# A change to a kernel

A Trainium2 kernel in raw Bass. Each change is traced through the code before it is run; then its result is given, and at the end why.

## The inputs

From the reference program:

~~~python
D_MODEL = 1024
BATCH = 1
SEQ = 512
DEPTH = 2
CTX_LEN = 256
GRID_W = 64
D_MIX = D_MODEL
W_ATTN = D_MIX // 4
W_FOURIER = D_MIX // 4
W_CONV = D_MIX // 4
W_POOL = D_MIX // 4
HEAD_DIM = 64
N_Q_HEADS = W_ATTN // HEAD_DIM
N_KV_HEADS = 2
Q_PER_KV = N_Q_HEADS // N_KV_HEADS
N_FOURIER_HEADS = 4
FOURIER_HEAD_DIM = W_FOURIER // N_FOURIER_HEADS
CONV_WIDTH = 31
POOL_WINDOWS = (2, 4, 8, 16)
POOL_GROUP = W_POOL // len(POOL_WINDOWS)
D_FF = -(-(8 * D_MODEL) // (3 * 256)) * 256
ROPE_THETA = 10000.0
Q_BLOCK = 128
EPS = 1e-6
ATTN_SCALE = HEAD_DIM ** -0.5
OFF_Q = 0
OFF_K = OFF_Q + N_Q_HEADS * HEAD_DIM
OFF_V = OFF_K + N_KV_HEADS * HEAD_DIM
OFF_F = OFF_V + N_KV_HEADS * HEAD_DIM
OFF_C = OFF_F + W_FOURIER
OFF_P = OFF_C + 2 * W_CONV
D_IN = OFF_P + W_POOL
RET_HEADS = 8
RET_DK = 64
RET_DV = 128
RET_CHUNK = 128
CONV_W = 1024
CONV_K = 3
MLA_HEADS = 8
MLA_NOPE = 128
MLA_ROPE = 64
MLA_DV = 128
Q_LORA = 384
KV_LORA = 256
ATTN_BLOCK = 128
ROPE_BASE = 10000.0
def setup_inputs(seed=0):
    out = dict(first_inputs(seed))
    for name, value in second_inputs(seed + 1).items():
        if name != "x":
            out[name + "_2"] = value
    return out
def setup_inputs(seed=0):
    import zlib
    import numpy as np
    out = dict(_drawn_inputs(seed))
    spreads = {}
    factors = {'g_norm1': 3.294,
     'q_norm_g': 8.0,
     'k_norm_g': 8.0,
     'conv_dw_b': 4.54,
     'conv_ln_g': 6.771,
     'conv_ln_b': 6.039,
     'pool_scale': 5.072,
     'post_norm_2': 3.716,
     'even_conv_b_2': 30.727,
     'ret_gn_2': 6.412,
     'q_a_norm_2': 8.0,
     'kv_a_norm_2': 4.925}
    for name, (base, spread) in spreads.items():
        noise = np.random.default_rng([zlib.crc32(name.encode()), seed]).standard_normal(out[name].shape)
        drawn = base * np.exp(spread * noise) if base else spread * noise
        out[name] = __import__('jax').numpy.asarray(drawn.astype(out[name].dtype))
    for name, factor in factors.items():
        out[name] = (out[name] * factor).astype(out[name].dtype)
    return out
~~~

## The kernel

This version passes the check below. Parts that the changes do not touch are left out, as marked.

~~~python
from contextlib import ExitStack
import numpy as np
import concourse.bass as bass
from concourse import mybir
F32 = mybir.dt.float32
F32R = mybir.dt.float32r
BF16 = mybir.dt.bfloat16
I32 = mybir.dt.int32
ALU = mybir.AluOpType
ACT = mybir.ActivationFunctionType
AX = mybir.AxisListType
P = 128
NX, NC = 512, 256
NT = NX + NC
DC = 8
# ... lines 16 to 20 left out
SBUF_END = 229312
# ... lines 22 to 33 left out
        self.name, self.kc, self.n, self.j0, self.at = name, kc, n, j0, at
# ... lines 35 to 49 left out
GEMM = {g.name: g for g in GEMMS}
# ... lines 51 to 59 left out
NTH = plain_count()
def units_of(q):
    at = [0, 4, 9, 15, 20]
# ... lines 63 to 84 left out
BANK, RANK = bank_table()
# ... lines 86 to 100 left out
    at = []
# ... lines 102 to 113 left out
def mod_loads():
# ... lines 115 to 117 left out
        before = mod_before(k)
# ... lines 119 to 126 left out
        else:
            at = MOD_AT[before - MOD_WOUT][0] + 4
        at = max([at, *out])
        out.setdefault(at, []).append(k)
# ... lines 131 to 137 stand in the diff
    order = panels[:4]
    for i in range(5):
        order += [("mod", MOD_PE + i), panels[4 + i]]
    cut = GEMM["wout0"].j0 + 2
    return order + panels[9:cut] + [("mod", k) for k in range(MOD_PE + 5, MOD_RING)] + panels[cut:]
NPANEL = sum(g.n for g in GEMMS)
KC_OF = [g.kc for g in GEMMS for _ in range(g.n)]
# ... lines 145 to 150 left out
    at = 0
# ... lines 152 to 166 left out
    at = 0
# ... lines 168 to 222 left out
RET_STEPS = [((0, 0, 512),), ((1, 512, 384), (3, 896, 128)), ((2, 1024, 256),)]
QK_ORDER = (0, 4, 1, 5, 2, 6, 3, 7)
# ... lines 225 to 228 left out
OPS, _at = {}, 0
for _name, _n in (("win0", 8), ("mix0", mix_ops(0)), ("fin00", 8), ("win1", 8), ("mix1", mix_ops(1)),
                  ("fin10", 8), ("eqk", 8), ("eg", 8), ("econv", 8), ("oin", 8), ("latent", 5), ("attn", 8), ("end", 0)):
    OPS[_name] = _at
    _at += _n
def build_program(nc, d):
    stack = ExitStack()
    with stack:
        base = nc.sbuf_base
        top = [(base + 63) // 64 * 64]
        def at(name, shape, dt, offset):
            return nc.alloc_sbuf_tensor_at(name, [P, shape], dt, offset=offset)
        def sb(name, width, dt=F32):
            t = at(name, width, dt, top[0])
            top[0] += (width * 4 + 63) // 64 * 64
            return t
        X = sb("resid", DC * NT)[:, :].rearrange("p (c t) -> p c t", c=DC)
        scratch_hi = top[0]
        XH = sb("operand_hi", DC * NT, F32R)[:, :].rearrange("p (c t) -> p c t", c=DC)
        scratch_lo = top[0]
        XL = sb("operand_lo", DC * NT, F32R)[:, :].rearrange("p (c t) -> p c t", c=DC)
        ring = [sb(f"ring{s}", DC * P) for s in range(RING)]
        whi = [sb(f"whi{s}", DC * P, F32R) for s in range(2)]
        wlo = [sb(f"wlo{s}", DC * P, F32R) for s in range(2)]
        par = sb("par", NPAR)
        con = sb("con", NCON)
        cosT, sinT = sb("cosT", NX), sb("sinT", NX)
        rope_tables = top[0] - 2 * NX * 4
        afac = sb("afac", 32)
# ... lines 258 to 263 stand in the diff
        def pa(name):
            a, w = PAR[name]
            return par[:, a:a + w]
# ... lines 267 to 288 left out
        zone = top[0] = max(top[0], region + 24 * NX * 4)
        W = [sb(f"work{s}", NT) for s in range(8)]
# ... lines 291 to 311 left out
        fsilu, fh = (at(f"ffn_{x}", NT, F32, top[0] - (2 - s) * NT * 4) for s, x in enumerate(("silu", "h")))
# ... lines 313 to 323 left out
        QK = sb("ret_qk", 8 * NX)[:, :].rearrange("p (c t) -> p c t", c=8)
        VE = sb("ret_v", 4 * 1024)[:, :].rearrange("p (b f) -> p b f", b=4)
        RT = sb("ret_r", 8 * NX)[:, :].rearrange("p (c t) -> p c t", c=8)
# ... lines 327 to 329 left out
        assert zone >= top[0]
        decay = [RT[:, 4 + s, :] for s in range(4)]
        scT = [at(f"scoresT{s}", 1280, F32, SBUF_END - 10 * DC * P + 5 * DC * P * s) for s in range(2)]
# ... lines 333 to 338 stand in the diff
            return t[:, 0:NX].rearrange("p (a t) -> p a t", a=2)
        phase()
        QN = sb("q_nope", 8 * NX)[:, :].rearrange("p (c t) -> p c t", c=8)
        KN = sb("k_nope", 8 * NX)[:, :].rearrange("p (c t) -> p c t", c=8)
        VO = sb("v_lat", 4 * 1024)[:, :].rearrange("p (b f) -> p b f", b=4)
        SG = sb("silu_gate", 8 * NX)[:, :].rearrange("p (c t) -> p c t", c=8)
        QR = X[:, :, NX:NT]
# ... lines 346 to 351 left out
        LKH, LKL = (at(f"latent_kv_{x}", 2 * NX, F32R, SBUF_END - 8 * DC * P + x_at * 4)[:, :].rearrange("p (c t) -> p c t", c=2)
# ... lines 353 to 355 left out
        WY = [at(f"work_out{s}", NX, F32, region + (8 + s) * NX * 4) for s in range(8)]
        gain = at("gain_rows", DC * P, F32, rope_tables)
        endD = top[0]
# ... lines 359 to 365 stand in the diff
            s, b = (i + (q > 0)) % 4, GEMM["fin00"].j0 % 2
            return w[b if s < 2 else 1 - b][:, 512 * (s % 2):512 * (s % 2) + 512]
        def whi_of(j):
# ... lines 369 to 373 left out
        F, S = ps("prod0", 1024), ps("prod1", 2048)
        G = [F, S[:, 0:1024]]
        M0, M1, MM = S[:, 1024:2048], ps("misc1", 512), ps("misc2", 512)
        UB4 = M0[:, 0:HN], M0[:, 512:512 + HN], M1[:, 0:HN], MM[:, 0:HN]
        def sem(name):
            return stack.enter_context(nc.semaphore(name))
        ring_landed = [sem(f"ring_landed{s}") for s in range(RING)]
        panel_done = sem("panel_done")
        bank_free = [sem("bank_free0"), sem("bank_free1")]
# ... lines 383 to 398 left out
        square_ready, square_added = sem("square_ready"), sem("square_added")
        t_ready, operand, operand_lo, odd_lo = sem("t_ready"), sem("operand"), sem("operand_lo"), sem("odd_lo")
        resid_ready = sem("resid_ready")
        conv_tick, dve_step, act_step = sem("conv_tick"), sem("dve_step"), sem("act_step")
        ft_ready, ft_copied, dft_landed, dft_used, fy_copied = (
            sem("ft_ready"), sem("ft_copied"), [sem(f"dft_landed{s}") for s in range(6)], sem("dft_used"), sem("fy_copied"))
        pair_scores, pair_negmax, pair_exp, pair_probs, pair_turned, pair_copied, pair_weighed = (
            sem("pair_scores"), sem("pair_negmax"), sem("pair_exp"), sem("pair_probs"), sem("pair_turned"), sem("pair_copied"),
            sem("pair_weighed"))
        mp_ready, rb_ready, turned, turn_copied = sem("mp_ready"), sem("rb_ready"), sem("turned"), sem("turn_copied")
        qk_normed, rot_ready, rope_done = sem("qk_normed"), sem("rot_ready"), sem("rope_done")
        scores_ready, negmax_ready, exp_done = sem("scores_ready"), sem("negmax_ready"), sem("exp_done")
        probs_ready, probsT_ready, probsT_copied, pv_done = (
            sem("probs_ready"), sem("probsT_ready"), sem("probsT_copied"), sem("pv_done"))
        ln_sum, ln_centered, ln_scaled, ln_act, pool_ready = (
            sem("ln_sum"), sem("ln_centered"), sem("ln_scaled"), sem("ln_act"), sem("pool_ready"))
# ... lines 415 to 420 stand in the diff
            sem("token_square"), sem("token_bias"), sem("token_root"), sem("token_out"))
        def landed(eng, what):
            r = PLACE[what]
            eng.wait_ge(ring_landed[r % RING], 16 * (r // RING + 1))
        def freed(eng, j):
            eng.wait_ge(bank_free[BANK[j]], RANK[j])
# ... lines 427 to 432 left out
        def ret_bank(step, a):
            return (M0[:, 512:1024], MM[:, 0:512])[a] if step == 1 else (F[:, 512:1024], S[:, 512:1024])[a]
# ... lines 435 to 440 left out
        def _(sp):
# ... lines 442 to 525 left out
        def _(pool):
# ... lines 527 to 557 left out
        def _(pe):
            n = dict(sq=0, inst=0, rope=0, turn=0, added=0, direct=0, spread=0, fy=0)
            def panel(name, p, high, low, width, first, stop, order=range(DC), ready=None):
# ... lines 561 to 566 left out
                for i in range(first, stop):
# ... lines 568 to 571 left out
                    segs = [s for s in SEGS if s[0] < width]
# ... lines 573 to 578 left out
            def big(name, high, low, width, ready=0, after=None, hidden=None, begin=0, panels=None):
                g = GEMM[name]
                def first_ready(k):
                    if name in MODULATED and k % 2:
                        pe.wait_ge(odd_lo, DC // 2 * MODULATED.index(name) + k // 2 + 1)
                    elif hidden is not None:
                        pe.wait_ge(h_lo, hidden + k + 1)
                    else:
                        wait(pe, operand_lo, ready + k + 1)
                two = name in TWO_FIRST and begin == 0
                for i in range(g.kc + 1 if two else 0):
                    for p in range(2):
                        if 0 <= i - p < g.kc:
                            panel(name, p, high, low, width(p) if callable(width) else width, i - p, i - p + 1, ready=first_ready)
                for p in range(2 if two and after is not None else 0):
                    after(p)
                for p in range(2 if two else begin, g.n if panels is None else panels):
                    panel(name, p, high, low, width(p) if callable(width) else width, 0, g.kc, ready=None if p else first_ready)
                    if after is not None:
                        after(p)
            xh, xl = (lambda k: XH[:, k, :]), (lambda k: XL[:, k, :])
# ... lines 600 to 630 left out
            def sum_squares(nchunks, width, sq_tiles, by_head=False, total=None, out=None, gap=0):
                out = MM if out is None else out
                h, nb = (2, width // P) if by_head else (1, width // P)
                sel = co("half") if by_head else ones[:, 0:1]
                wait(pe, sd_ready, n["inst"])
                if total is not None:
                    n["added"] += DC - 1
                    pe.wait_ge(square_added, n["added"])
                for c in range(nchunks):
                    if total is None:
                        n["direct"] += 1
                        pe.wait_ge(sq_ready, n["direct"])
                    square = sq_tiles[n["sq"] % 2] if total is None else total
                    for tb in range(nb):
                        t = tb * P + (gap if tb > 3 else 0)
                        mm = pe.matmul(out[:, h * tb:h * tb + h], square[:, t:t + P], sel,
                                       start=(c == 0 and tb == 0), stop=(c == nchunks - 1 and tb == nb - 1),
                                       skip_group_check=True)
                    mm.then_inc(sq_used, 1)
                    n["sq"] += 1
                n["inst"] += 1
# ... lines 652 to 654 left out
            def spread_roots(width, sq_tiles, free=None):
                pe.wait_ge(rs_ready, n["spread"] + 1)
                if free is not None:
                    free()
                r = sq_tiles[2 + n["spread"] % 2]
                for tb in range(width // P):
                    mm = pe.transpose(M0[:, tb * P:(tb + 1) * P], r[:, tb * P:(tb + 1) * P], ident)
                mm.then_inc(rb_ready, 1)
                n["spread"] += 1
            def rms(nchunks, width, sq_tiles, by_head=False, free=None, total=None):
                wait(pe, rope_done, n["rope"])
                wait(pe, ret_copied, 8 if n["rope"] > 8 else 0)
                keep_busy(4 if total is not None else 0)
                sum_squares(nchunks, width, sq_tiles, by_head, total)
                keep_busy(3)
                spread_roots(width, sq_tiles, free)
                keep_busy(5 if width == NX else 8)
# ... lines 672 to 748 left out
            def mixers(l):
                width, segs = tok(l)
# ... lines 751 to 766 left out
                def between(i, c):
                    for step in BETWEEN[l].get((i, c), []):
                        kind = step[0]
                        if kind == "panel":
                            _, p, first, stop = step
# ... lines 772 to 784 left out
                        elif kind == "dft":
                            _, s, a, tb = step
                            t0, tn = segs[s]
# ... lines 788 to 823 left out
                        elif kind == "wf":
                            _, m, b = step
# ... lines 826 to 828 left out
                        elif kind == "pointwise":
                            _, m, b = step
# ... lines 831 to 833 left out
                        elif kind == "pool":
                            _, m, b = step
                            pe.wait_ge(pool_ready, 2 * (l + 1))
                            product(kind, m, b, lambda k: wpl[:, m, :], lambda k, s: pp[:, m, PP_AT[s]:PP_AT[s] + segs[s][1]], 1)
                def scores(i):
                    h, q0, nq, k0, nk = pairs[i]
                    wait(pe, pair_exp, 2 * (before + i))
                    for qb in range(nq):
                        for c0 in range(0, nk, NX):
                            cn = min(NX, nk - c0)
# ... lines 844 to 872 left out
                def wout(p, first, stop):
                    def ready(k):
# ... lines 875 to 950 left out
            for l in range(2):
                width, segs = tok(l)
                if l == 1:
                    rms(1, NT, W, total=fh)
                def qk_norm(p, l=l):
                    if 2 <= p - 3 <= 5:
                        sum_squares(1, win_width(l, p - 1), W, True)
                    if 2 <= p - 4 <= 5:
                        spread_roots(win_width(l, p - 2), W, lambda: wait(pe, qk_normed, 4 * l + p - 6))
# ... lines 960 to 968 left out
                big(f"wout{l}", xh, xl, width, begin=2)
                rms(1, width, W, total=W[1])
                for q in range(4):
                    if l or q == 0:
                        big(f"fin{l}{q}", xh, xl, width, ready=OPS[f"fin{l}0"], panels=None if l else PLAIN_FIRST)
# ... lines 974 to 980 stand in the diff
            def rotate_chunk(p):
                if 0 <= p < 8:
                    freed(pe, GEMM["eqk"].j0 + p)
                    rotate(QK[:, QK_ORDER[p], :], co("perm2"))
            def ret_scores_step(pair, step):
                if step == 0:
                    pe.wait_ge(rope_done, 8 + 2 * pair + 2)
                wait(pe, ret_masked, 3 * pair - (1 if step == 1 else 0) if step < 2 else 3 * pair + 1)
                if step == 1 and pair == 0:
                    pe.wait_ge(sd_ready, n["inst"])
# ... lines 991 to 997 left out
            def ret_weigh(h):
# ... lines 999 to 1002 left out
                    pe.wait_ge(rope_done, 16)
                steps = [s for step in RET_STEPS for s in step]
                for q, (jb, c0, cn) in enumerate(steps):
# ... lines 1006 to 1013 stand in the diff
                    if p:
                        ret_weigh(p - 2)
                    ret_scores_step(p // 2, 0)
# ... lines 1017 to 1021 left out
                if p == 7:
                    pe.wait_ge(ret_masked, 11)
                    sum_squares(1, NX, W)
            def eg_after(p):
                if p == 0:
                    turn_value("ev", last("ev"), 0)
                if p < 2:
                    ret_weigh(6 + p)
# ... lines 1030 to 1036 stand in the diff
            big("econv", xh, xl, NX)
            big("eout1", lambda k: MH[:, k, :], lambda k: ML[:, k, :], NX, ready=OPS["econv"])
            rms(1, NX, W, total=W[1])
            rms(DC, NX, W, free=lambda: pe.wait_ge(resid_ready, DC))
            big("oin", xh, xl, NX, ready=OPS["oin"])
            def latent_norm(p):
# ... lines 1043 to 1046 left out
                elif p == 3:
                    spread_roots(NX, WL, lambda: pe.wait_ge(t_ready, 4 * DC + 8 + 8 + 3))
# ... lines 1049 to 1073 left out
            big("ov", lambda k: LKH[:, k, :], lambda k: LKL[:, k, :], NX,
                after=lambda p: turn_value("ov", GEMM["ov"].j0 + p - 1) if p else None)
# ... lines 1076 to 1079 left out
        def _(act):
            n = dict(sq=0, added=0, inst=0, mp=0, t=0, turn=0, fy=0)
            eps = co("eps")
            def high(j):
                if j < NPANEL and j not in HALVED:
                    w = KC_OF[j] * P
                    landed(act, ("panel", j))
                    nc.scalar.activation(whi_of(j)[:, 0:w], ring[PLACE["panel", j] % RING][:, 0:w], ACT.Copy).then_inc(hi_ready, 1)
            def stage(name, evac=None, after=None, norm_follows=False, panels=None):
                g = GEMM[name]
                for p in panels or range(g.n):
                    j, b = g.j0 + p, BANK[g.j0 + p]
                    act.wait_ge(panel_done, NTH[j])
                    if evac is not None:
                        evac(p, G[b], bank_free[b])
                    if norm_follows and p >= g.n - 2:
                        after(p)
                        if p == g.n - 2:
                            high(j + 2)
                    else:
                        if j + 2 not in THIRD:
                            high(j + 2)
                        if after is not None:
                            after(p)
# ... lines 1104 to 1122 left out
            def halves(q):
                a, b, c, d = UB4
                first, count = units_of(q)[0], 7 * len(units_of(q))
                fout = GEMM[f"fout0{q}"].j0
                free = max(i for i in range(count) if (i + (q > 0)) % 4 < 2)
# ... lines 1128 to 1166 left out
            def rms(sources, width, Wt, ready):
                for c, src in enumerate(sources):
                    ready(c)
                    wait(act, sq_used, n["sq"] - 1)
                    nc.scalar.activation(Wt[n["sq"] % 2][:, 0:width], src, ACT.Square).then_inc(sq_ready, 1)
                    n["sq"] += 1
# ... lines 1173 to 1179 left out
            def root(width, dim, heads=1, source=None, load=False):
                source = MM if source is None else source
                if load:
                    nc.scalar.activation(scrap[:, 0:1], eps, ACT.Sqrt)
                act.wait_ge(sq_used, n["sq"])
                wait(act, rs_ready, n["inst"] - 1)
                k, a = heads * width // P, 12 * (n["inst"] % 2)
                nc.scalar.activation(rootT[:, a:a + k], source[:, 0:k], ACT.Sqrt, bias=eps,
                                     scale=1.0 / dim).then_inc(sd_ready, 1)
                n["inst"] += 1
# ... lines 1190 to 1234 left out
            def normed_high(dst, k, Wt):
                for c in range(k):
                    act.wait_ge(t_ready, n["t"] + 1)
                    n["t"] += 1
                    nc.scalar.activation(dst[:, c, 0:NX], Wt[6 + c % 2][:, 0:NX], ACT.Copy).then_inc(operand, 1)
# ... lines 1240 to 1289 left out
            def mixers(l, win_out):
                width, segs = tok(l)
                pairs, ends, nb, fb, before = pairs1(l), pair_ends(l), width // P, 6 * l, 10 * l
                wide = ACC_W if l == 0 else NX
                def between(i, c):
                    for step in BETWEEN[l].get((i, c), []):
# ... lines 1296 to 1303 left out
                        elif kind == "dft" and step[3] in (3, 5):
                            _, s, a, _ = step
                            t0, tn = segs[s]
# ... lines 1307 to 1319 left out
                        elif kind in ("wf", "pointwise", "pool"):
                            _, m, b = step
# ... lines 1322 to 1324 left out
                def exps(i):
                    _, _, nq, _, nk = pairs[i]
# ... lines 1327 to 1365 left out
            for l in range(2):
                width, segs = tok(l)
# ... lines 1368 to 1403 left out
                def chunk_square(c, g, width, tile, total):
                    square(c, X[:, c, 0:width], width, tile, total, lambda c: freed(act, g.j0 + c))
# ... lines 1406 to 1411 left out
                for q in range(4):
# ... lines 1413 to 1435 left out
                    if l or q == 0:
                        stage(g.name, silu, hidden_high, panels=None if l else range(PLAIN_FIRST))
                    if l == 0:
                        halves(q)
                    def next_weights(p, q=q):
                        if p == 6:
                            half_weights(q + 1, 0)
# ... lines 1443 to 1456 stand in the diff
                for h in (2 * pair, 2 * pair + 1):
                    act.dma_start(decay[h % 4], d["decay"][h]).then_inc(decay_landed[h % 4], 16)
            def by_token(dst, p, half=None):
                act.wait_ge(turned, n["turn"] + 1)
                half = 512 * (n["turn"] % 2) if half is None else half
                nc.scalar.activation(dst[:, :, p * P:(p + 1) * P], M0[:, half:half + 512].rearrange("p (b f) -> p b f", b=4),
                                     ACT.Copy).then_inc(turn_copied, 1)
                n["turn"] += 1
            def value_out(name, tiles):
                return lambda p, src, free: nc.scalar.activation(tiles[(GEMM[name].j0 + p) % 2][:, 0:NX], src[:, 0:NX],
                                                                 ACT.Copy).then_inc(free, 1)
            def head_copy(h):
# ... lines 1469 to 1471 left out
                nc.scalar.activation(RT[:, h, :], M1[:, 0:NX], ACT.Copy).then_inc(ret_copied, 1)
            def head_square(h):
                rms([RT[:, h, :]], NX, W, lambda _: act.wait_ge(ret_copied, h + 1))
            def ev_after(p):
# ... lines 1476 to 1483 left out
                    head_square(0)
                elif p == 7:
                    root(NX, 128)
# ... lines 1487 to 1498 stand in the diff
                if p < 2:
                    head_copy(6 + p)
                if p + 1 < 8:
                    root(NX, 128)
                if p + 2 < 8:
                    head_square(p + 2)
                act.wait_ge(t_ready, n["t"] + 1)
                n["t"] += 1
                nc.scalar.activation(MH[:, p, :], W[6 + p % 2][:, 0:NX], ACT.Copy).then_inc(operand, 1)
            stage("eg", eg_out, eg_norm)
            stage("eout0")
# ... lines 1510 to 1517 stand in the diff
                    nc.scalar.activation(MH[:, p // 4, :], ce_z[:, 0:NX], ACT.Copy).then_inc(operand, 1)
            stage("econv", ce_out, ce_high)
            n["t"] += 8
            stage("eout1", None, lambda p: square(p, Y[:, p, :], NX, W[0], W[1], lambda c: freed(act, GEMM["eout1"].j0 + c)), True)
            root(NX, 1024, load=True)
            high(GEMM["oin"].j0 + 1)
            rms([X[:, c, 0:NX] for c in range(DC)], NX, W, lambda c: act.wait_ge(resid_ready, c + 1))
# ... lines 1525 to 1527 left out
            def oin_out(p, src, free):
                nc.scalar.activation(LAT[:, p, :] if p < 5 else kr[:, 0:NX], src[:, 0:NX], ACT.Copy).then_inc(free, 1)
# ... lines 1530 to 1571 left out
            for b in range(4):
# ... lines 1573 to 1575 left out
                nc.scalar.activation(stat[:, 12 + b:13 + b], stat[:, 4 + b:5 + b], ACT.Sqrt, bias=stat[:, 8 + b:9 + b],
                                     scale=1.0 / 1024).then_inc(token_root, 1)
        @block.vector
        def _(dve):
            n = dict(inst=0, step=0, rope=0, squared=0, added=0, spread=0, op=0, conv=0, tap=0)
            def link(ins):
                n["step"] += 1
                ins.then_inc(dve_step, 1)
                dve.wait_ge(dve_step, n["step"])
# ... lines 1585 to 1597 left out
                nc.vector.tensor_copy(Wt[2 + n["inst"] % 2][:, 0:width].rearrange("p (k f) -> p k f", k=k),
                                      r.unsqueeze(2).broadcast_to([P, k, P // heads])).then_inc(rs_ready, 1)
# ... lines 1600 to 1610 left out
            def invert(width, Wt):
                invert_roots(width, Wt)
                return inverted(width)
            def low_operand(dst, src, hi, scale=None):
                dve.wait_ge(operand, n["op"] + 1)
                if scale is None:
                    ins = nc.vector.tensor_tensor(dst, src, hi.bitcast(F32), ALU.subtract)
                else:
                    ins = nc.vector.scalar_tensor_tensor(dst, src, scale, hi.bitcast(F32), ALU.mult, ALU.subtract)
                ins.then_inc(operand_lo, 1)
                n["op"] += 1
# ... lines 1622 to 1628 left out
            def first_norm():
                def low(c):
                    dve.wait_ge(operand, c + 1)
                    for s, (t0, tn) in enumerate(SEGS):
                        ins = nc.vector.scalar_tensor_tensor(XL[:, c, t0:t0 + tn], W[4 + c % 4][:, t0:t0 + tn],
                                                             pa("mod0")[:, 2 * c + s:2 * c + s + 1],
                                                             XH[:, c, t0:t0 + tn].bitcast(F32), ALU.add, ALU.subtract)
                    ins.then_inc(operand_lo, 1)
                invert_roots(NT, W)
                for c in range(DC):
# ... lines 1639 to 1643 left out
                    for s, (t0, tn) in enumerate(SEGS):
                        ins = nc.vector.scalar_tensor_tensor(W[4 + c % 4][:, t0:t0 + tn], X[:, c, t0:t0 + tn],
# ... lines 1646 to 1653 left out
            def norm_mod(l, which, width):
# ... lines 1655 to 1658 left out
                def low(c):
                    dve.wait_ge(operand, ops + c + 1)
                    for s, (t0, tn) in enumerate(ws):
                        m = 2 * ((24 if which else 0) + c) + s
                        ins = nc.vector.scalar_tensor_tensor(XL[:, c, t0:t0 + tn], unsplit(name, c)[:, t0:t0 + tn],
                                                             pa(f"mod{l}")[:, m:m + 1],
                                                             XH[:, c, t0:t0 + tn].bitcast(F32), ALU.add, ALU.subtract)
                    ins.then_inc(operand_lo, 2)
                for c in range(DC):
# ... lines 1668 to 1671 left out
                    for s, (t0, tn) in enumerate(ws):
                        a = 16 * which + 8 * s + c
                        ins = nc.vector.scalar_tensor_tensor(unsplit(name, c)[:, t0:t0 + tn], X[:, c, t0:t0 + tn], afac[:, a:a + 1],
# ... lines 1675 to 1679 left out
            def norm_plain(sources, gain, Wt, high, low):
                r = invert(NX, Wt)
                for c in range(len(sources) + 1):
                    if c < len(sources):
                        if c >= 2:
                            dve.wait_ge(operand_lo, n["op"])
                        nc.vector.scalar_tensor_tensor(Wt[6 + c % 2][:, 0:NX], sources[c], gain[:, c:c + 1], r,
                                                       ALU.mult, ALU.mult).then_inc(t_ready, 1)
                    if c:
                        low_operand(low[:, c - 1, 0:NX], Wt[6 + (c - 1) % 2][:, 0:NX], high[:, c - 1, 0:NX])
            def norm_post(Yt, gain, Wt):
                r = invert(NX, Wt)
                for c in range(DC):
# ... lines 1693 to 1704 stand in the diff
                for s in conditions:
                    col = par[:, PAR["mod0"][0] + 2 * k + s:PAR["mod0"][0] + 2 * k + s + 1]
                    nc.vector.tensor_tensor_reduce((junk, w)[s][:, 0:DC * P], w[:, 0:DC * P], silu_c[:, 1024 * s:1024 * (s + 1)],
# ... lines 1708 to 1726 left out
            def modulation(l, which):
                m3 = pa(f"mod{l}").rearrange("p (m s) -> p m s", s=2)
                for s in range(2):
                    ins = nc.vector.scalar_tensor_tensor(afac[:, 16 * which + 8 * s:16 * which + 8 * s + 8],
# ... lines 1731 to 1742 stand in the diff
                    for s, (t0, tn) in enumerate(segs):
                        col = 2 * (m0 + p) + s
                        ins = nc.vector.scalar_tensor_tensor(X[:, p, t0:t0 + tn], G[b][:, t0:t0 + tn],
                                                             pa(f"mod{l}")[:, col:col + 1],
                                                             X[:, p, t0:t0 + tn], ALU.mult, ALU.add)
                    ins.then_inc(bank_free[b], 1)
                    if after is not None:
# ... lines 1750 to 1755 stand in the diff
                A, B, one, two = UA, UB, slice(0, HN), slice(HN, NT)
                for k, (o, x, y) in enumerate(((A[:, :, one], A[:, :, two], A[:, :, one]), (A[:, :, two], B[:, :, two], A[:, :, two]),
                                               (B[:, :, two], B[:, :, two], A[:, :, one]), (B[:, :, one], B[:, :, one], B[:, :, two]))):
# ... lines 1759 to 1767 left out
            def weight_sums(q, u):
                A11, _, A21, A22 = raw(q, u)
# ... lines 1770 to 1776 left out
            def last_weight_sum(q, u):
                _, A12, _, _ = raw(q, u)
# ... lines 1779 to 1781 left out
            def sum_low(q, i):
                u, idx = units_of(q)[0] + i // 7, i % 7
                _, A12, A21, _ = raw(q, u)
# ... lines 1785 to 1842 left out
            def attention():
                def tops(i):
                    nk, s = P * (units2[i][1] + 1), 2 * (i % 4)
                    dve.wait_ge(scores_ready, i + 1)
                    for a in range(2):
                        diag = unit_bank(i, a)[:, nk - P:nk]
                        ins = nc.vector.tensor_tensor(diag, diag, co("mask"), ALU.add)
# ... lines 1850 to 1882 left out
            def mixers(l, beside, behind):
                width, segs = tok(l)
                pairs, ends, before = pairs1(l), pair_ends(l), 10 * l
                wide = ACC_W if l == 0 else NX
                def between(i, c):
                    for step in BETWEEN[l].get((i, c), []):
# ... lines 1889 to 1903 left out
                        elif kind in ("wf", "pointwise", "pool"):
                            _, m, b = step
# ... lines 1906 to 1908 left out
                def tops(i):
                    _, _, nq, _, nk = pairs[i]
# ... lines 1911 to 1916 left out
                def norms(i):
                    _, _, nq, _, nk = pairs[i]
# ... lines 1919 to 1952 left out
            for l in range(2):
                width, segs = tok(l)
# ... lines 1955 to 2025 left out
                def pooling(c, part, g=g, segs=segs):
# ... lines 2027 to 2041 left out
                    for s, (t0, tn) in enumerate(segs):
                        a = PP_AT[s]
                        for side, q in enumerate((a, a + tn - 8)):
                            tab = co("edge")[:, 16 * c + 8 * side:16 * c + 8 * side + 8]
                            ins = nc.vector.tensor_tensor(pB[:, q:q + 8], pB[:, q:q + 8], tab, ALU.mult)
                    link(ins)
                    for s, (t0, tn) in enumerate(segs):
                        a = PP_AT[s]
                        ins = nc.vector.scalar_tensor_tensor(pp[:, c, a:a + tn], pB[:, a:a + tn], co("invw")[:, c:c + 1],
# ... lines 2051 to 2078 left out
                for q in range(4):
# ... lines 2080 to 2106 left out
                    def beside_fout(p, l=l, q=q):
                        if l == 0 and q < 3 and p == 6:
                            weight_sums(q + 1, units_of(q + 1)[0])
                        elif l == 0 and q < 3 and p == 7:
# ... lines 2111 to 2127 stand in the diff
                    for a in range(2):
# ... lines 2129 to 2138 stand in the diff
                nc.vector.scalar_tensor_tensor(RT[:, h, :], RT[:, h, :], pa("gn")[:, h:h + 1], r, ALU.mult,
                                               ALU.mult).then_inc(ret_normed, 1)
# ... lines 2141 to 2151 stand in the diff
                    dve.wait_ge(turn_copied, 10)
                nc.vector.tensor_tensor(W[6 + p % 2][:, 0:NX], W[4 + p % 2][:, 0:NX], RT[:, p, :], ALU.mult).then_inc(t_ready, 1)
                low_operand(ML[:, p, :], W[6 + p % 2][:, 0:NX], MH[:, p, :])
            g = GEMM["eout0"]
            for p in range(8):
                j, b = g.j0 + p, BANK[g.j0 + p]
                dve.wait_ge(panel_done, NTH[j])
                nc.vector.tensor_copy(Y[:, p, :], G[b][:, 0:NX]).then_inc(bank_free[b], 1)
            g = GEMM["econv"]
            ops, cwa, cba = OPS["econv"], PAR["cw"][0], PAR["cb"][0]
            link(nc.vector.memset(ce_u[:, 0:2], 0.0))
# ... lines 2163 to 2173 stand in the diff
                    freed(dve, j)
                    w = [par[:, 3 * i + cwa + t:3 * i + cwa + t + 1] for t in range(3)]
# ... lines 2176 to 2190 stand in the diff
            freed(dve, last("eout0"))
            freed(dve, last("eout0") - 1)
            for p in range(8):
                j, b = g.j0 + p, BANK[g.j0 + p]
                dve.wait_ge(panel_done, NTH[j])
                nc.vector.tensor_tensor(Y[:, p, :], G[b][:, 0:NX], Y[:, p, :], ALU.add).then_inc(bank_free[b], 1)
# ... lines 2197 to 2377 left out
~~~

## The check

Each version is built for the chip and then run in the instruction-level simulator with its race detector on. The run must end, and the outputs must be finite and agree with the reference within bounds. A version can fail by a data race, a semaphore race, a deadlock, NaN or inf, wrong values, a read of memory that it has not written, or a refusal by the build. The simulator fills memory that was never written with NaN and refuses most reads of bytes that still belong to an earlier tile.

## Change 1, to the kernel above

~~~diff
--- before.py
+++ after.py
@@ -131,7 +131,7 @@
     assert sum(out.values(), []) == sorted(sum(out.values(), [])) and list(out) == sorted(out)
     return out
 MOD_LOADS = mod_loads()
-TWO_FIRST = ("win0", "fin00", "win1", "fin10", "eqk", "oin")
+TWO_FIRST = ("win0", "fin00", "win1", "fin10", "oin")
 THIRD = {GEMM[name].j0 + 2: name for name in TWO_FIRST}
 def ring_order():
     panels = [("panel", j) for g in GEMMS for j in range(g.j0, g.j0 + g.n)]
@@ -258,6 +258,7 @@
         stat = sb("stat", 32)
         rootT = sb("rootT", 24)
         scrap = sb("scrap", 1)
+        rcol = sb("root_col", 4)
         top[0] += (scratch_hi - top[0]) % 512
         region = top[0]
         silu_c = at("silu_c", 2 * DC * P, F32, SBUF_END - 8 * DC * P)
@@ -333,6 +334,8 @@
         ce_c, ce_u, ce_y, ce_s, ce_z = (at(n, NX + 2, F32, zone + i * 2112)
                                         for i, n in enumerate(("ce_c", "ce_u", "ce_y", "ce_s", "ce_z")))
         vfE = W[5:7]
+        rB, r2B, cosR, sinR = (at(x, NX, F32, zone + 8 * NT * 4 + i * NX * 4) for i, x in enumerate(("root_rows", "root_squared", "cos_root", "sin_root")))
+        assert zone + 8 * NT * 4 + 4 * NX * 4 <= SBUF_END - 10 * DC * P
         beside = at("angles", 2 * HID * NT, F32, region)[:, :].rearrange("p (c t) -> p c t", c=2 * HID)
         ang, turns, k_, *trig_in = (beside[:, 2 * s:2 * s + 2, NX:NT] for s in range(5))
         def half_rows(t):
@@ -359,7 +362,7 @@
         assert max(endA, endB) <= SBUF_END - 10 * DC * P and endD <= SBUF_END - 8 * DC * P
         third = {}
         for name, hi_at, lo_at in (("win0", 768 + 2 * DC * P, 768 + 3 * DC * P), ("fin00", after_sums // 4, after_sums // 4 + DC * P), ("win1", NT, 3 * NT),
-                                  ("eqk", 16 * NX, 18 * NX), ("oin", 0, 13 * NX)):
+                                  ("oin", 0, 13 * NX)):
             third[name] = [at(f"{which}_{name}", DC * P, F32R, region + 4 * o) for which, o in (("whi", hi_at), ("wlo", lo_at))]
         third["fin10"] = third["fin00"]
         def weight_slot(w, q, i):
@@ -415,6 +418,7 @@
         decay_landed, ret_scores, ret_masked, ret_pv, ret_copied, ret_normed = (
             [sem(f"decay_landed{s}") for s in range(4)], sem("ret_scores"), sem("ret_masked"), sem("ret_pv"), sem("ret_copied"), sem("ret_normed"))
         ce_tick, trig = sem("ce_tick"), sem("trig")
+        root_kept, gate_silu = sem("root_kept"), sem("gate_silu")
         resid_turned, resid_copied, gain_landed, token_done = (
             sem("resid_turned"), sem("resid_copied"), sem("gain_landed"), sem("token_done"))
         token_square, token_bias, token_root, token_out = (
@@ -974,7 +978,6 @@
                     if l == 0:
                         halves(q)
                     big(f"fout{l}{q}", lambda k: HH[:, k, :], lambda k: HL[:, k, :], width, hidden=CHUNKS[l, q])
-            rms(1, NX, W, total=fh)
             def turn_value(name, j, half=None):
                 freed(pe, j)
                 turn((vfD if name == "ov" else vfE)[j % 2], NX // P, lambda: wait(pe, turn_copied, n["turn"] - (half is None)), half)
@@ -1006,8 +1009,16 @@
                     mm = pe.matmul(M1[:, jb * P:NX], VE[:, jb, h * P:(h + 1) * P], scT[h % 2][:, c0:c0 + cn],
                                    start=(q == 0), stop=(q == 3))
                 mm.then_inc(ret_pv, 1)
+            def eqk_after(p):
+                if p == 0:
+                    sum_squares(1, NX, W, total=fh)
+                elif p == 1:
+                    spread_roots(NX, W)
+                rotate_chunk(p - 1)
             def ev_after(p):
                 rotate_chunk(7 if p == 0 else 8)
+                if p == 1:
+                    pe.wait_ge(root_kept, 1)
                 if p:
                     turn_value("ev", GEMM["ev"].j0 + p - 1, 0)
                 if p % 2 == 0:
@@ -1030,7 +1041,7 @@
                 spread_roots(NX, W, lambda: pe.wait_ge(*((ret_normed, p) if p else (turn_copied, 10))))
                 if p < 7:
                     sum_squares(1, NX, W)
-            big("eqk", xh, xl, NX, ready=OPS["eqk"], after=lambda p: rotate_chunk(p - 1))
+            big("eqk", xh, xl, NX, ready=OPS["eqk"], after=eqk_after)
             big("ev", xh, xl, NX, after=ev_after)
             big("eg", xh, xl, NX, after=eg_after)
             big("eout0", lambda k: MH[:, k, :], lambda k: ML[:, k, :], NX, ready=OPS["eg"])
@@ -1443,14 +1454,16 @@
                         elif p == 7:
                             for i in (1, 2, 3):
                                 half_weights(q + 1, i)
-                    if q == 3:
-                        stage(f"fout{l}3", None, lambda p, l=l: chunk_square(p, GEMM[f"fout{l}3"], width, fsilu, fh), True)
+                    def square_and_high(p, g=GEMM["fout13"]):
+                        chunk_square(p, g, NX, fsilu, fh)
+                        nc.scalar.activation(XH[:, p, 0:NX], X[:, p, 0:NX], ACT.Copy, scale=pa("pre")[:, p:p + 1]).then_inc(operand, 1)
+                    if q == 3 and l == 0:
+                        stage("fout03", None, lambda p: chunk_square(p, GEMM["fout03"], width, fsilu, fh), True)
+                    elif q == 3:
+                        stage("fout13", None, square_and_high)
                     else:
                         stage(f"fout{l}{q}", None, None if l else next_weights)
-            root(NX, 1024, load=True)
-            high(GEMM["eqk"].j0 + 1)
-            high(GEMM["eqk"].j0 + 2)
-            normed_high(XH, DC, W)
+            nc.scalar.activation(scrap[:, 0:1], eps, ACT.Sqrt)
             def load_decay(pair):
                 if pair > 1:
                     act.wait_ge(ret_masked, 3 * (pair - 1))
@@ -1487,12 +1500,12 @@
                     head_square(1)
             for pair in range(2):
                 load_decay(pair)
-            stage("eqk", lambda p, src, free: nc.scalar.activation(QK[:, QK_ORDER[p], :], src[:, 0:NX], ACT.Copy).then_inc(free, 1))
+            stage("eqk", lambda p, src, free: nc.scalar.activation(QK[:, QK_ORDER[p], :], src[:, 0:NX], ACT.Copy).then_inc(free, 1),
+                  lambda p: root(NX, 1024) if p == 0 else None)
             stage("ev", value_out("ev", vfE), ev_after)
             def eg_out(p, src, free):
-                if p > 1:
-                    act.wait_ge(t_ready, n["t"] - 1)
-                nc.scalar.activation(W[4 + p % 2][:, 0:NX], src[:, 0:NX], ACT.Silu).then_inc(free, 1)
+                freed(act, GEMM["eg"].j0 + p)
+                nc.scalar.activation(W[4 + p % 2][:, 0:NX], W[4 + p % 2][:, 0:NX], ACT.Silu).then_inc(gate_silu, 1)
             def eg_norm(p):
                 if p == 0:
                     by_token(VE, 7, 0)
@@ -1510,8 +1523,8 @@
             t0 = n["t"]
             def ce_out(p, src, free):
                 if p % 4 == 3:
-                    act.wait_ge(t_ready, t0 + p // 4)
-                    nc.scalar.activation(ce_s[:, 0:NX], src[:, 0:NX], ACT.Silu).then_inc(free, 1)
+                    freed(act, GEMM["econv"].j0 + p)
+                    nc.scalar.activation(ce_s[:, 0:NX], ce_s[:, 0:NX], ACT.Silu).then_inc(gate_silu, 1)
             def ce_high(p):
                 if p % 4 == 3:
                     act.wait_ge(t_ready, t0 + p // 4 + 1)
@@ -1693,12 +1706,12 @@
                     t = Wt[4 + c % 2][:, 0:NX]
                     link(nc.vector.scalar_tensor_tensor(t, Yt[:, c, :], gain[:, c:c + 1], r, ALU.mult, ALU.mult))
                     nc.vector.tensor_tensor(X[:, c, 0:NX], X[:, c, 0:NX], t, ALU.add).then_inc(resid_ready, 1)
-            def rope(chunk, tmp, three=False):
+            def rope(chunk, tmp, three=False, tables=(sinT, cosT)):
                 view = (lambda a: a.rearrange("p (a t) -> p a t", a=2)) if three else (lambda a: a)
                 dve.wait_ge(rot_ready, n["rope"] + 1)
                 n["rope"] += 1
-                link(nc.vector.tensor_tensor(view(tmp), view(M1[:, 0:NX]), view(sinT[:, :]), ALU.mult))
-                link(nc.vector.tensor_tensor(chunk, chunk, view(cosT[:, :]), ALU.mult))
+                link(nc.vector.tensor_tensor(view(tmp), view(M1[:, 0:NX]), view(tables[0][:, :]), ALU.mult))
+                link(nc.vector.tensor_tensor(chunk, chunk, view(tables[1][:, :]), ALU.mult))
                 nc.vector.tensor_tensor(chunk, chunk, view(tmp), ALU.add).then_inc(rope_done, 1)
             def modulate(k, w, conditions=range(2)):
                 wait(dve, mod_step, mods_done(k - 1) + conditions[0])
@@ -1731,12 +1744,14 @@
                                                          m3[:, 8 + 24 * which:16 + 24 * which, s], 1.0,
                                                          pa(("g1", "g2")[which] + str(l)), ALU.add, ALU.mult)
                 link(ins)
-            def gated_add(name, l, segs, m0, after=None, squares=None):
+            def gated_add(name, l, segs, m0, after=None, squares=None, low=None):
                 g = GEMM[name]
                 for p in range(g.n):
                     j, b = g.j0 + p, BANK[g.j0 + p]
                     if p and squares is not None:
                         add_square(p - 1, *squares)
+                    if p and low is not None:
+                        low(p - 1)
                     dve.wait_ge(panel_done, NTH[j])
                     if m0 == 40:
                         dve.wait_ge(mod_step, mods_done(48 * l + m0 + p))
@@ -1750,6 +1765,8 @@
                         after(p)
                 if squares is not None:
                     add_square(7, *squares)
+                if low is not None:
+                    low(7)
             def operand_sums():
                 dve.wait_ge(odd_lo, DC // 2)
                 dve.wait_ge(whole_ready, DC // 2)
@@ -2111,17 +2128,27 @@
                             sum_low(q + 1, 1)
                             sum_low(q + 1, 2)
                         mod_beside(GEMM[f"fout{l}{q}"].j0 + p)
-                    gated_add(f"fout{l}{q}", l, segs, 40, beside_fout, (width, fsilu, fh) if q == 3 else None)
+                    def gained_low(c):
+                        low_operand(XL[:, c, 0:NX], X[:, c, 0:NX], XH[:, c, 0:NX], pa("pre")[:, c:c + 1])
+                    gated_add(f"fout{l}{q}", l, segs, 40, beside_fout, (width, fsilu, fh) if q == 3 else None,
+                              gained_low if (l, q) == (1, 3) else None)
                 freed(dve, last(f"fout{l}3"))
                 freed(dve, last(f"fout{l}3") - 1)
                 if l == 0:
                     dve.wait_ge(mod_step, mods_done(MOD_NEXT - 1))
                     modulation(1, 0)
-            norm_plain([X[:, c, 0:NX] for c in range(DC)], pa("pre")[:, 0:8], W, XH, XL)
+            root = rootT[:, 12 * (n["inst"] % 2):12 * (n["inst"] % 2) + 4]
+            r = invert(NX, W)
+            nc.vector.tensor_copy(rB[:, :], r).then_inc(root_kept, 1)
+            dve.wait_ge(root_kept, 1)
+            nc.vector.tensor_copy(rcol[:, :], root)
+            nc.vector.tensor_tensor(r2B[:, :], rB[:, :], rB[:, :], ALU.mult)
             dve.wait_ge(act_step, 2)
+            nc.vector.tensor_tensor(sinR[:, :], sinT[:, :], rB[:, :], ALU.mult)
+            link(nc.vector.tensor_tensor(cosR[:, :], cosT[:, :], rB[:, :], ALU.mult))
             for p in range(8):
                 freed(dve, GEMM["eqk"].j0 + p)
-                rope(QK[:, QK_ORDER[p], :], W[4][:, 0:NX])
+                rope(QK[:, QK_ORDER[p], :], W[4][:, 0:NX], tables=(sinR, cosR))
             for pair in range(4):
                 for step in range(3):
                     dve.wait_ge(ret_scores, 3 * pair + step + 1)
@@ -2129,10 +2156,10 @@
                         if step == 0:
                             dve.wait_ge(decay_landed[2 * (pair % 2) + a], 16 * (pair // 2 + 1))
                             wait(dve, ret_pv, 2 * pair - 1 + a)
-                        for _, c0, cn in RET_STEPS[step]:
+                        for jb, c0, cn in RET_STEPS[step]:
                             o = c0 - RET_STEPS[step][0][1]
-                            ins = nc.vector.tensor_tensor(scT[a][:, c0:c0 + cn], ret_bank(step, a)[:, o:o + cn],
-                                                          decay[2 * (pair % 2) + a][:, 0:cn], ALU.mult)
+                            ins = nc.vector.scalar_tensor_tensor(scT[a][:, c0:c0 + cn], ret_bank(step, a)[:, o:o + cn], rcol[:, jb:jb + 1],
+                                                                 decay[2 * (pair % 2) + a][:, 0:cn], ALU.mult, ALU.mult)
                     ins.then_inc(ret_masked, 1)
             def head_normed(h):
                 r = inverted(NX)
@@ -2141,11 +2168,14 @@
             invert_roots(NX, W)
             g = GEMM["eg"]
             for p in range(8):
+                dve.wait_ge(panel_done, NTH[g.j0 + p])
+                nc.vector.tensor_tensor(W[4 + p % 2][:, 0:NX], G[BANK[g.j0 + p]][:, 0:NX], rB[:, :],
+                                        ALU.mult).then_inc(bank_free[BANK[g.j0 + p]], 1)
                 head_normed(p)
                 if p < 7:
                     invert_roots(NX, W)
                 dve.wait_ge(ret_normed, p + 1)
-                freed(dve, g.j0 + p)
+                dve.wait_ge(gate_silu, p + 1)
                 if p > 1:
                     dve.wait_ge(operand_lo, n["op"] - 1)
                 elif p == 0:
@@ -2163,11 +2193,10 @@
             for p in range(g.n):
                 i, u = p // 4, p % 4
                 j, b = g.j0 + p, BANK[g.j0 + p]
-                if u < 3:
-                    dve.wait_ge(panel_done, NTH[j])
+                dve.wait_ge(panel_done, NTH[j])
                 if u == 0:
                     dve.wait_ge(operand_lo, ops + i)
-                    nc.vector.tensor_copy(ce_c[:, 0:NX], G[b][:, 0:NX]).then_inc(bank_free[b], 1)
+                    nc.vector.tensor_tensor(ce_c[:, 0:NX], G[b][:, 0:NX], r2B[:, :], ALU.mult).then_inc(bank_free[b], 1)
                 elif u == 1:
                     freed(dve, j - 1)
                     nc.vector.tensor_tensor(ce_u[:, 2:NX + 2], G[b][:, 0:NX], ce_c[:, 0:NX], ALU.mult).then_inc(bank_free[b], 1)
@@ -2176,15 +2205,18 @@
                     nc.vector.tensor_scalar(ce_y[:, 0:NX], ce_u[:, 0:NX], w[0], par[:, i + cba:i + cba + 1], ALU.mult,
                                             ALU.add).then_inc(ce_tick, 1)
                     for t in (1, 2):
-                        dve.wait_ge(ce_tick, 3 * i + t)
+                        dve.wait_ge(ce_tick, 4 * i + t)
                         nc.vector.scalar_tensor_tensor(ce_y[:, 0:NX], ce_u[:, t:NX + t], w[t], ce_y[:, 0:NX], ALU.mult,
                                                        ALU.add).then_inc(ce_tick, 1)
+                    dve.wait_ge(ce_tick, 4 * i + 3)
+                    nc.vector.tensor_tensor(ce_y[:, 0:NX], ce_y[:, 0:NX], rB[:, :], ALU.mult).then_inc(ce_tick, 1)
                 elif u == 2:
-                    dve.wait_ge(ce_tick, 3 * i + 3)
+                    dve.wait_ge(ce_tick, 4 * i + 4)
                     nc.vector.tensor_tensor(ce_c[:, 0:NX], G[b][:, 0:NX], ce_y[:, 0:NX], ALU.mult).then_inc(bank_free[b], 1)
                 else:
+                    nc.vector.tensor_tensor(ce_s[:, 0:NX], G[b][:, 0:NX], rB[:, :], ALU.mult).then_inc(bank_free[b], 1)
                     freed(dve, j - 1)
-                    freed(dve, j)
+                    dve.wait_ge(gate_silu, 8 + i + 1)
                     nc.vector.tensor_tensor(ce_z[:, 0:NX], ce_c[:, 0:NX], ce_s[:, 0:NX], ALU.mult).then_inc(t_ready, 1)
                     low_operand(ML[:, i, :], ce_z[:, 0:NX], MH[:, i, :])
             g = GEMM["eout1"]
~~~

### Trace

1. Hunks in order.
- `TWO_FIRST` and `third` lose "eqk". `rcol` adds 64 bytes. `rB, r2B, cosR, sinR` sit at zone+24576, 2048 bytes each. Semaphores `root_kept` and `gate_silu` are new.
- PE: `rms(1, NX, W, total=fh)` goes. `eqk_after` puts its sums and spread after panels 0 and 1. `ev_after` waits on `root_kept`.
- ACT: fout13 writes `XH` as X times "pre". `root`, two `high` calls and `normed_high(XH, DC, W)` go. A root follows eqk panel 0. The silus of eg and econv work in place.
- DVE: `rope` takes tables, `gated_add` takes `low`, and `norm_plain` for eqk goes. The root is applied in rope, score masking, eg and econv. `ce_tick` goes to four per group.

2. Weights. Does eqk panel 1 still get its high part? With `norm_follows` off, fout13 p=6 calls `high(eqk.j0)` and p=7 calls `high(eqk.j0+1)`. Eqk p=0 calls `high(j0+2)`, which is no longer in `THIRD`. The order j0, j0+1, j0+2 is kept.

3. Operands. At fout13 p=0, DVE adds into X[0] and increments `bank_free`. ACT squares after `freed`, then writes XH[0] and increments `operand`. DVE at p=1 runs `add_square(0)`, then `low(0)`, which waits for `operand` and writes XL[0]. The middle trip p=4 does low(3), and the tail does low(7). All eight pairs are made, and each wait needs only earlier work. XH's last readers, the fin13 panels, precede fout13 on PE, and matmuls complete in program order. The low part is X*pre-XH, which matches the scaled high copy.

4. Root timing. PE eqk panel 0 needs only operands. `sum_squares` then writes MM[:, 0:4] and ACT takes the root after its panel 0 copy. DVE inverts, PE after panel 1 spreads into M0[:, 0:512], and DVE copies that to `rB`. Could PE block before feeding DVE? The spread waits for `rs_ready`, which needs the root after panel 0, so there is no cycle. Could turns overwrite M0 early? The first ev turn is at p=1, after `pe.wait_ge(root_kept, 1)`. Step 1 scores in M0 use columns 512:1024, another bank. MM for step 1 is guarded by `pe.wait_ge(sd_ready, n["inst"])`.

5. DVE chain. `rB` is waited for before r2B and sinR read it. `rcol`, r2B and sinR have no wait of their own, but `link` on cosR follows them in the strict FIFO queue. `root` has the parity taken before `invert`. Whether the reciprocal is done in place is in left-out lines. The bytes above W end by assertion below `scT`; another tenant there cannot be seen. The address of `fh` hangs on a `top[0]` set in left-out lines too.

6. Algebra. Queries and keys get r from cosR and sinR. Values get r through `rcol[:, jb:jb + 1]` on transposed scores: jb=0,1,3,2 is the key block, with tokens on partitions. Econv: `ce_c` gets r squared, its product with raw panel 1 carries both roots, and `ce_y` with its bias takes the r meant for raw panel 2. The gate gets r before silu. The values agree.

7. eg by hand. At p=0 DVE waits for the panel, writes W[4] and frees the bank; ACT applies silu and gives `gate_silu`=1. At p=1 W[5] may be `vfE`, but panel 1 follows `turn_value("ev", last("ev"), 0)` on PE, and DVE waits for panel 1. At p=2 W[4] is rewritten after DVE's own read and after gate 1. At p=7 it waits for 8. ACT's `eg_norm(p-1)` needs `t_ready` of p-1, which DVE gave. Each new PSUM operand is the only PSUM tensor of its instruction, so it is legal.

8. econv by hand. i=0: ticks 1, 2, 3 and 4, with waits 1, 2, 3 and then 4 at u=2. i=4 starts at 16 and waits 17, 18, 19, 20. i=7 ends at 32. `gate_silu` waits 9 to 16, and ACT gives eight after the first eight. ce_s is written after the panel wait, and read after the gate. This closes.

9. Removed increments. The old `norm_plain` gave `t_ready` eight times, and `normed_high` advanced ACT's counter by eight. ACT's relative waits follow the removal: eg uses `n["t"] + 1` and econv `t0 + p // 4 + 1`. One absolute wait does not: PE's latent norm has `pe.wait_ge(t_ready, 4 * DC + 8 + 8 + 3)`, which is 51, and no hunk touches it.

10. Is 51 still reachable? After the early norms, the producers before the latents were eqk 8, eg 8, econv 8 and oin 8, giving 32; now they give 24. The rest comes from `first_norm` and `norm_mod`, whose increment lines are left out. If 51 was exact (the third increment of the first latent norm), those norms gave 16. The constant then reads as four DC units plus eg and econv. After the change only 40 come before the latents, and the latent five reach 45. PE would wait for 51 before spreading the second latent root, with no later producer in front of it. If the modulated norms give 8 each, 32 in all, then 56 come before the latents and the wait passes.

11. Which reading fits? The form, with +3 for the first latent's chunks, is that of an exact count. Three norms halve some work by parity (`odd_lo`, an increment of 2), so fewer than 32 is plausible. A contribution below 22 leaves 51 unreached even with all five latents. The deciding lines are left out.

12. Weighing. Data movement, banks, tables and the new counters close. The riskiest new storage is `rB` above W, guarded only by the assertion against `scT`. The strongest suspicion is the untouched absolute count on `t_ready` after eight increments were removed. The forecast is that PE stops at the second latent root, held with limited confidence because the increments of the early norms are not printed.

Verdict before the run: it deadlocks (chance of passing: 44 in 100).

### Result

The version passed the check. It also gave the right result on a Trainium2 chip.

## Why change 1 passed

A near version deadlocked:

~~~text
DeadlockException: Deadlock detected!
simulate(): machine quiescent with 29 timeline(s) still parked — deadlock:
  core 0 I-10424: parked on SemWait { wait: SyncWait { sync_type: semaphore, id: 193, ant_name: Some("turn_copied"), wait_mode: sem_ge_imm, wait_value: Some(10), wait_reg: None }, receive_overhead_ns: 29 }
  core 0 I-1528: parked on SemWait { wait: SyncWait { sync_type: semaphore, id: 131, ant_name: Some("hi_ready"), wait_mode: sem_ge_imm, wait_value: Some(173), wait_reg: None }, receive_overhead_ns: 35 }
[cut]
~~~

From that version to this one:

~~~diff
--- before.py
+++ after.py
@@ -2169,10 +2169,10 @@
             g = GEMM["eg"]
             for p in range(8):
+                dve.wait_ge(panel_done, NTH[g.j0 + p])
+                nc.vector.tensor_tensor(W[4 + p % 2][:, 0:NX], G[BANK[g.j0 + p]][:, 0:NX], rB[:, :],
+                                        ALU.mult).then_inc(bank_free[BANK[g.j0 + p]], 1)
                 head_normed(p)
                 if p < 7:
                     invert_roots(NX, W)
-                dve.wait_ge(panel_done, NTH[g.j0 + p])
-                nc.vector.tensor_tensor(W[4 + p % 2][:, 0:NX], G[BANK[g.j0 + p]][:, 0:NX], rB[:, :],
-                                        ALU.mult).then_inc(bank_free[BANK[g.j0 + p]], 1)
                 dve.wait_ge(ret_normed, p + 1)
                 dve.wait_ge(gate_silu, p + 1)
~~~

The easiest place to break is the first trip of eg. ACT's `eg_out` no longer reads the bank; it begins with `freed(act, GEMM["eg"].j0 + p)` and so needs DVE's root product. Only afterwards does `eg_norm(0)` call `by_token(VE, 7, 0)`, which raises `turn_copied`. After panel 0, PE's spread is held by `(turn_copied, 10)`, and DVE's `head_normed(0)` begins with `inverted(NX)`, which needs that spread (its body is not printed).

The near version ran `head_normed(p)` before the product into `W[4 + p % 2]`. DVE then waits for PE, PE for ACT's turn copy, and ACT for DVE's `bank_free`. The message shows a wait on `turn_copied` for 10, likely PE's. The wait on `hi_ready` for 173 is likely a follower, since ACT cannot reach its next `high`.

Here `dve.wait_ge(panel_done, NTH[g.j0 + p])` and the product come first. Panel 0's matmuls precede `eg_after(0)` on PE, so DVE can free the bank, ACT goes on and the cycle is open. In the kernel before the change, ACT's silu read PSUM and freed the bank itself, so this edge was absent. The deciding rule, from the code and message: each in-order queue must issue what frees another before any wait whose chain needs that freeing.

The trace in hindsight. Steps 10 to 12 went wrong; step 9 is true, since the wait is absolute and no hunk touches it. The later steps leaned to reading `pe.wait_ge(t_ready, 4 * DC + 8 + 8 + 3)` as an exact count. An exact count and a looser lower bound look alike in that expression, and step 11 supported exactness with `odd_lo` and an increment of 2, which belong to other semaphores. The run passed, so 51 was reached; the early norms' share stays unprinted. The arithmetic was also loose: the second latent root can count only the first latent's three increments, so the threshold was 24 from the early norms, not 22, and the assumed 16 would give 43, not 45.

Step 7 walked eg but skipped `head_normed(p)`, between the product and the gate wait. It never joined PE's `(turn_copied, 10)` with `by_token(VE, 7, 0)` standing behind `freed(act, ...)`. Those printed lines show why the product must come first. The data checks in steps 2, 3, 6 and 8 agree with the result.

To carry over. When a bank's evacuation moves from one engine to another, trace the first trip across all queues and check that the new evacuation is issued before any wait whose chain passes through what the old engine issues only after its own wait for that evacuation. An absolute semaphore threshold is not shown to be exact by its form; count its producers before forecasting a hang.
